# A change to a kernel

A Trainium2 kernel in raw Bass for eight cores. Each change is traced through the code before it is run; then its result is given, and at the end why.

## The inputs

From the reference program:

~~~python
D_MODEL = 1024
BATCH = 4
SEQ = 8192
DEPTH = 1
D_MIX = D_MODEL
D_CONV = D_MIX // 2
D_ATTN = D_MIX - D_CONV
ATTN_HEAD_DIM = 64
N_ATTN_HEADS = D_ATTN // ATTN_HEAD_DIM
CONV_WIDTH = 31
D_FF = -(-8 * D_MODEL // (3 * 256)) * 256
Q_BLOCK = 128
EPS = 1e-6
D_IN = 2 * D_CONV + 3 * D_ATTN + N_ATTN_HEADS
kernel_name = "hymba_conformer_fox_sandwich"
def setup_inputs(seed: int = 0) -> dict:
    key = jax.random.key(seed)
    ks = jax.random.split(key, 16)
    f32 = jnp.float32
    def nrm(k, shape, scale):
        return jax.random.normal(k, shape, f32) * scale
    def gain(k, n):
        return 1.0 + nrm(k, (DEPTH, n), 0.02)
    return {
        "x": jax.random.normal(ks[0], (BATCH, SEQ, D_MODEL), f32),
        "g_mix_pre": gain(ks[1], D_MODEL),
        "w_in": nrm(ks[2], (DEPTH, D_MODEL, D_IN), D_MODEL ** -0.5),
        "b_forget": 3.0 + nrm(ks[3], (DEPTH, N_ATTN_HEADS), 0.5),
        "conv_w": nrm(ks[4], (DEPTH, CONV_WIDTH, D_CONV), CONV_WIDTH ** -0.5),
        "conv_b": nrm(ks[5], (DEPTH, D_CONV), 0.02),
        "conv_ln_g": gain(ks[6], D_CONV),
        "conv_ln_b": nrm(ks[7], (DEPTH, D_CONV), 0.02),
        "w_out": nrm(ks[8], (DEPTH, D_MIX, D_MODEL), D_MIX ** -0.5),
        "g_mix_post": gain(ks[9], D_MODEL),
        "g_ffn_pre": gain(ks[10], D_MODEL),
        "w_gate": nrm(ks[11], (DEPTH, D_MODEL, D_FF), D_MODEL ** -0.5),
        "w_up": nrm(ks[12], (DEPTH, D_MODEL, D_FF), D_MODEL ** -0.5),
        "w_down": nrm(ks[13], (DEPTH, D_FF, D_MODEL), D_FF ** -0.5),
        "g_ffn_post": gain(ks[14], D_MODEL),
    }
~~~

## The kernel

This version passes the check below. Parts that the changes do not touch are left out, as marked.

~~~python
import numpy as np
import concourse.bass as bass
import concourse.mybir as mybir
from concourse.bass_utils import run_bass_kernel_spmd
F32 = mybir.dt.float32
BF16 = mybir.dt.bfloat16
AF = mybir.ActivationFunctionType
ALU = mybir.AluOpType
D = 1024
S = 8192
NB = 4
DCONV = 512
DATT = 512
NH = 8
CW = 31
DFF = 2816
DIN = 2568
EPS = 1e-6
CH = 512
NCH = S // CH
NOWN = NCH // 2
NBLK = S // 128
NFB = DFF // 128
NFG = NFB // 2
HALO = 32
UW = HALO + CH
WIN = CH + 28
C_VAL, C_GATE, C_Q, C_K, C_V, C_F = 0, 512, 1024, 1536, 2048, 2560
V_GPRE, V_GPOST, V_GFPRE, V_GFPOST = 0, 8, 16, 24
V_CB, V_LNG, V_LNB = 32, 36, 40
V_BF = 44
V_HG, V_HB = 76, 80
NV = 84
COMPUTE = ("pe", "act", "dve", "pool")
ALL_ENG = ("pe", "act", "dve", "pool", "sp")
class _Op:
    __slots__ = ("eng", "fn", "is_dma", "semkey", "idx", "w_eng", "w_dma", "flag", "clock", "dma_n", "seq")
class Prog:
    def __init__(self, nc, tag):
        self.nc, self.tag = nc, tag
        self.ops = {e: [] for e in ALL_ENG}
        self.last_w, self.readers = {}, {}
        self.clock = {e: {} for e in ALL_ENG}
        self.dma_ops = {}
        self.ncomp = {e: 0 for e in ALL_ENG}
        self.bufs = []
        self.ov = {}
        self.nseq = 0
    def place(self, off, size, keys):
        new = [(k, off + lo, off + hi) for k, lo, hi in keys]
        for k, lo, hi in new:
            self.ov.setdefault(k, [k])
            for k2, lo2, hi2 in self.bufs:
                if lo < hi2 and lo2 < hi:
                    self.ov[k].append(k2)
                    self.ov[k2].append(k)
        self.bufs.extend(new)
    def _record(self, eng, fn, reads, writes, is_dma, semkey):
        op = _Op()
        op.eng, op.fn, op.is_dma, op.semkey = eng, fn, is_dma, semkey
# ... lines 61 to 94 left out
        for d in op.w_eng.values():
            d.flag = True
            for kk, vv in d.clock.items():
                if clk.get(kk, 0) < vv:
# ... lines 99 to 121 left out
    def op(self, eng, fn, reads=(), writes=()):
        return self._record(eng, fn, tuple(reads), tuple(writes), False, None)
    def dma(self, q, fn, reads=(), writes=(), sem=None):
        return self._record(q, fn, tuple(reads), tuple(writes), True, sem)
    def emit(self):
        nc = self.nc
        esem = {e: nc.alloc_semaphore(name=f"{self.tag}_es_{e}") for e in COMPUTE}
        dsem = {k: nc.alloc_semaphore(name=f"{self.tag}_ds_{i}") for i, k in enumerate(self.dma_ops)}
        build_program.semnames = {f"{self.tag}_ds_{i}": str(k) for i, k in enumerate(self.dma_ops)}
        val = {}
        for e in COMPUTE:
            c = 0
            for o in self.ops[e]:
                if (not o.is_dma) and o.flag:
                    c += 1
                    val[(e, o.idx)] = c
        getter = {"pe": "tensor", "act": "scalar", "dve": "vector", "pool": "gpsimd", "sp": "sync"}
        with nc.Block() as block:
            for e in ALL_ENG:
                def body(eng, e=e):
                    for o in self.ops[e]:
                        for sk, n in o.w_dma.items():
                            eng.wait_ge(dsem[sk], 16 * n)
                        for de, d in o.w_eng.items():
                            eng.wait_ge(esem[de], val[(de, d.idx)])
                        ins = o.fn(eng)
                        if o.is_dma:
                            ins.then_inc(dsem[o.semkey], 16)
                        elif o.flag:
                            ins.then_inc(esem[e], 1)
                    if e == "sp":
                        for k, lst in self.dma_ops.items():
                            eng.wait_ge(dsem[k], 16 * len(lst))
                getattr(block, getter[e])(body)
class Rot:
    def __init__(self, n):
        self.n, self.i = n, 0
    def next(self):
        r = self.i % self.n
        self.i += 1
        return r
MM = 512 / 2400.0
NKV = 5
NPT = 4
NQ = 4
NWR = 6
def build_program():
    nc = bass.Bass("TRN2", target_bir_lowering=False)
    dt_in = lambda name, shape: nc.dram_tensor(name, shape, F32, kind="ExternalInput").ap()
# ... lines 171 to 177 left out
    wd_d = dt_in("w_down", [8, 128, NFB, 128])
    vecs_d = dt_in("vecs", [128, NV])
    cst_d = dt_in("consts", [128, 2, 128])
    cw4_d = dt_in("cw4", [128, 8, 16])
    m32_d = dt_in("m32", [128, 32])
    yT_d = nc.dram_tensor("yT", [NOWN, 128, 8, CH], F32, kind="ExternalOutput").ap()
    scr = lambda name, shape: nc.dram_tensor(name, shape, BF16).ap()
# ... lines 185 to 194 left out
    P = Prog(nc, "p")
    top = [0]
    base0 = (nc.sbuf_base + 63) // 64 * 64
    ESZ = {F32: 4, BF16: 2}
    class Buf:
        def __init__(self, name, shape, dt, parts=1, cur=top, planes=0):
            n = int(np.prod(shape[1:])) * ESZ[dt]
            off = cur[0]
            cur[0] = off + (n + 31) // 32 * 32
            self.name, self.off, self.size = name, off, n
            self.t = nc.alloc_sbuf_tensor_at("s_" + name, shape, dt, offset=base0 + off)
            self.keys = [(name, i) for i in range(planes or parts)]
            P.place(off, n, [(k, 0, n) for k in self.keys] if planes else
                    [((name, i), i * n // parts, (i + 1) * n // parts) for i in range(parts)])
        def __getitem__(self, ix):
            return self.t[ix]
    B = Buf
    vecs = B("vecs", [128, NV], F32)
    identb = B("identb", [128, 128], BF16)
    tri = B("tri", [128, 128], F32)
    ones_bf = B("ones_bf", [128, 128], BF16)
    ones_f = B("ones_f", [128, 128], F32)
    epsb = B("epsb", [128, 1], F32)
    kring = [B(f"kr{i}", [80, 1024], BF16) for i in range(NKV)]
    vring = [B(f"vr{i}", [128, 8, 65], BF16) for i in range(NKV)]
# ... lines 220 to 226 left out
    BP = lambda name, shape, dt, parts=1, planes=0: Buf(name, shape, dt, parts, pc, planes)
    winKV = BP("winKV", [128, 8, 1032], BF16, planes=2)
    winQ = BP("winQ", [128, 8, 512], BF16)
    winG = BP("winG", [128, 8, 1024], BF16)
    xs = BP("xs", [128, 8, CH], F32, parts=8)
    hT = [BP(f"hT{i}", [128, 8, CH], BF16, parts=8) for i in range(3)]
# ... lines 233 to 261 left out
    OV = lambda name, shape, dt, over, parts=1, d=0: Buf(name, shape, dt, parts, [over.off + d])
    vst = OV("vst", [128, NH, 8, 65], BF16, sqr[0])
    ust.append(OV("ust2", [128, CH], BF16, hlA, 1, 1024))
    assert hlA.off + 1024 >= vst.off + vst.size
    wout = Buf("wout", [128, 8, D], BF16, cur=[winKV.off], planes=4)
    mix = OV("mix", [128, 8, CH], F32, u4, 8)
    x1 = [OV("x1_0", [128, 8, CH], F32, xs, 8), OV("x1_1", [128, 8, CH], F32, w4, 8)]
    at = OV("at", [128, 4, CH], BF16, hT[1])
    cv = OV("cv", [128, 4, CH], BF16, hT[1], 1, 4096)
    h2 = OV("h2", [128, 8, CH], BF16, hT[0], 8)
    wr = [OV(f"wr{i}", [128, 2048], BF16, o, 1, d) for i, (o, d) in
          enumerate(((winQ, 0), (winQ, 4096), (hT[2], 0), (hT[2], 4096), (kst, 0), (qst, 0)))]
    actA = OV("actA", [128, 16, CH], BF16, winG, 16)
    actB = OV("actB", [128, 6, CH], BF16, mean, 6)
    sa = [OV(f"sa{i}", [128, CH], F32, kst, 1, 4096 + 2048 * i) for i in range(2)]
    assert acc.off == w4.off + 8192 and lrs.off == mean.off + 4096
    actT = lambda f: actA[:, f, :] if f < 16 else actB[:, f - 16, :]
# ... lines 279 to 281 left out
    pbig = nc.alloc_psum_tensor("pbig", [128, 8, 512], F32)
    pb = [pbig[:, i, :] for i in range(8)]
    fb = Rot(3)
    taken = {}
    class Bank(int):
        pass
    def bank():
        b = Bank(5 + fb.next())
        taken[int(b)] = b
        return b
    def PB(b):
        assert not isinstance(b, Bank) or taken[int(b)] is b
        return ("pb", int(b))
    V = lambda off, n=1: vecs[:, off:off + n]
    def ld(q, buf, out, in_, reads=(), sem=None, keys=None):
        keys = buf.keys if keys is None else keys
        P.dma(q, lambda e: e.dma_start(out=out, in_=in_), reads=reads, writes=keys, sem=sem or buf.name)
    def st(q, out, in_, reads, writes, sem):
        P.dma(q, lambda e: e.dma_start(out=out, in_=in_), reads=reads, writes=writes, sem=sem)
    later = []
    def defer(tag, fns, first=1, every=1):
        later.append([first, every, tag, list(fns)])
    def tick():
        for it in list(later):
            it[0] -= 1
            if it[0] <= 0 and it[3]:
                it[0] = it[1]
                it[3].pop(0)()
            if not it[3] and it in later:
                later.remove(it)
    def flush(tag):
        for it in [x for x in later if x[2] == tag]:
            while it[3]:
                it[3].pop(0)()
            if it in later:
                later.remove(it)
    def mm(out, lhsT, rhs, start, stop, reads, wkey, **kw):
        P.op("pe", lambda e: e.matmul(out, lhsT=lhsT, rhs=rhs, start=start, stop=stop, **kw), reads=reads, writes=[wkey])
    def group(nk, lhs, rhs, out, reads, b, cost=MM, step=4):
        for k in range(nk):
            mm(out, lhs(k), rhs(k), k == 0, k == nk - 1, reads(k), PB(b))
            if k % step == step - 1 and k < nk - 1:
                yield step * cost
        yield (nk - (nk - 1) // step * step) * cost
    def norm_tail(b, r, scale, ncol=CH):
        P.op("act", lambda e: e.activation(out=r[:, 0:ncol], in_=pb[b][:, 0:ncol], func=AF.Ln, bias=epsb[:, 0:1], scale=scale),
             reads=[PB(b)] + epsb.keys, writes=r.keys)
        P.op("act", lambda e: e.activation(out=r[:, 0:ncol], in_=r[:, 0:ncol], func=AF.Exp, scale=-0.5), reads=r.keys, writes=r.keys)
    sqrot, sqbusy = Rot(2), [False, False]
    def sq_pair(src, k, first, ss, bank_=None, eng="pool"):
        slot = [None]
        def one():
            if first:
                d = ss
            else:
                slot[0] = sqrot.next()
                assert not sqbusy[slot[0]]
                sqbusy[slot[0]] = True
                d = sqr[slot[0]]
            P.op("act", lambda e: e.activation(out=d[:], in_=src[:, k, :] if bank_ is None else pb[bank_][:], func=AF.Square),
                 reads=[src.keys[k] if bank_ is None else PB(bank_)], writes=d.keys)
        def two():
            if not first:
                d = sqr[slot[0]]
                sqbusy[slot[0]] = False
                P.op(eng, lambda e: e.tensor_tensor(out=ss[:], in0=ss[:], in1=d[:], op=ALU.add), reads=ss.keys + d.keys, writes=ss.keys)
        return one, two
    def sq_steps(src, n, ss, hl):
        pr = [sq_pair(src, k, k == 0, ss) for k in range(n)]
        def step(k):
            def f():
                if k > 0:
                    pr[k - 1][1]()
                if k < n:
                    pr[k][0]()
            return f
        return [step(k) for k in range(n + 1)] + [lambda: split(ss, hl)]
    def split(ss, hl, eng="pool"):
        P.op(eng, lambda e: e.tensor_copy(out=hl[:, 0, :], in_=ss[:]), reads=ss.keys, writes=[hl.keys[0]])
        P.op(eng, lambda e: e.tensor_tensor(out=hl[:, 1, :], in0=ss[:], in1=hl[:, 0, :], op=ALU.subtract),
             reads=ss.keys + [hl.keys[0]], writes=[hl.keys[1]])
    def stats(t, n, b, k0=0):
        yield from group(n, lambda k: ones_bf[:], lambda k: t[:, k0 + k, :], pb[b][:], lambda k: ones_bf.keys + [t.keys[k0 + k]], b)
# ... lines 365 to 371 left out
    def cvt_one():
        o, i_, key = cvt.pop(0)
        P.dma("pool", lambda e: e.dma_start(out=o, in_=i_), writes=[key], sem=("cvt", key[0], key[1]))
        cvt_done.add(key)
    bulk = []
    def bulk_flush(tag):
        for t in [t for t in bulk if t[0] == tag]:
            bulk.remove(t)
            t[1]()
    def x_piece(i, g, q="pool"):
        ld(q, xs, xs[:, 2 * g:2 * g + 2, :], xT_d[i, :, 2 * g:2 * g + 2, :], keys=xs.keys[2 * g:2 * g + 2], sem=("xs" + q, g))
    def load_x(i):
        for g in range(4):
            x_piece(i, g, "sp")
    def scale_by(src, goff, r, dst, k):
        return lambda: P.op("dve", lambda e: e.scalar_tensor_tensor(
            out=dst[:, k, :], in0=src[:, k, :], scalar=V(goff + k), in1=r[:], op0=ALU.mult, op1=ALU.mult),
            reads=[src.keys[k]] + vecs.keys + r.keys, writes=[dst.keys[k]])
    WK = {"k": winKV.keys[0:1], "v": winKV.keys[1:2], "q": winQ.keys, "g": winG.keys}
    def proj_T(H, W, c0, b, wk):
        yield from group(8, lambda k: W[:, k, c0:c0 + 128], lambda k: H[:, k, :], pb[b][:], lambda k: WK[wk] + [H.keys[k]], b)
    def norm_sq(i):
        flush("h")
        flush("x")
        bulk_flush("x")
        defer("sq", [lambda k=k: P.op("act", lambda e: e.activation(out=sq[:, k, :], in_=xs[:, k, :], func=AF.Square),
                                      reads=[xs.keys[k]], writes=[sq.keys[k]]) for k in range(8)])
    def norm_fin(i, nxt=NCH, every=2):
        flush("sq")
        b = bank()
        yield from stats(sq, 8, b)
        norm_tail(b, rstd, 1.0 / D)
        defer("h", [scale_by(xs, V_GPRE, rstd, hT[i % 3], k) for k in range(8)], 2, every)
        if nxt < NCH:
            defer("x", [lambda g=g: bulk.append(("x", lambda: x_piece(nxt, g))) for g in range(4)], 4 + 2 * every, 2 * every)
    def c_logits(i, bf_):
        o = 32 * (i % 2)
        P.op("dve", lambda e: e.tensor_tensor(out=zt[:, o:o + 32], in0=pb[bf_][:, 0:32], in1=V(V_BF, 32), op=ALU.add),
             reads=[PB(bf_)] + vecs.keys, writes=zt.keys)
    def c_chain(j):
        P.op("act", lambda e: e.activation(out=et[:], in_=zt[:], func=AF.Exp, scale=-1.0), reads=zt.keys, writes=et.keys)
        P.op("act", lambda e: e.activation(out=lt[:], in_=et[:], func=AF.Ln, bias=1.0, scale=1.0), reads=et.keys, writes=lt.keys)
        def part2():
            b = bank()
            mm(pb[b][:, 0:64], tri[:], lt[:], True, True, tri.keys + lt.keys, PB(b))
            mm(pb[b][:, 64:128], ones_f[:], lt[:], True, True, ones_f.keys + lt.keys, PB(b))
            P.op("dve", lambda e: e.tensor_copy(out=tot[:], in_=pb[b][:, 0:128]), reads=[PB(b)], writes=tot.keys)
        def part2a(tb):
            def f():
                P.op("pool", lambda e: e.tensor_tensor(out=cc[:, tb, :], in0=tot[:, tb * 8:tb * 8 + 8], in1=carry[:], op=ALU.add),
                     reads=tot.keys + carry.keys, writes=cc.keys)
                P.op("pool", lambda e: e.tensor_tensor(out=carry[:], in0=carry[:], in1=tot[:, 64 + tb * 8:72 + tb * 8], op=ALU.add),
                     reads=tot.keys + carry.keys, writes=carry.keys)
            return f
        f = lambda a: a[:].rearrange("p a h -> p (a h)")
        src = cm if j == 0 else cc
        def part2b():
            P.op("pool", lambda e: e.tensor_scalar(out=cs[:, 3, :], in0=f(cc), scalar1=-1.0, scalar2=None, op0=ALU.mult),
                 reads=cc.keys, writes=cs.keys)
            if j == 0:
                P.op("pool", lambda e: e.tensor_tensor(out=cm[:, 0:4, :], in0=cc[:, 0:4, :], in1=kmask[:].unsqueeze(2).to_broadcast([128, 4, NH]),
                                                       op=ALU.add), reads=cc.keys + kmask.keys, writes=cm.keys)
                P.op("pool", lambda e: e.tensor_copy(out=cm[:, 4:8, :], in_=cc[:, 4:8, :]), reads=cc.keys, writes=cm.keys)
            P.op("pool", lambda e: e.tensor_copy(out=cs[:, 0, :], in_=f(src)), reads=src.keys, writes=cs.keys)
        def part2c():
            P.op("pool", lambda e: e.tensor_tensor(out=f(c1), in0=f(src), in1=cs[:, 0, :], op=ALU.subtract),
                 reads=src.keys + cs.keys, writes=c1.keys)
            P.op("pool", lambda e: e.tensor_copy(out=cs[:, 1, :], in_=f(c1)), reads=c1.keys, writes=cs.keys)
            P.op("pool", lambda e: e.tensor_tensor(out=cs[:, 2, :], in0=f(c1), in1=cs[:, 1, :], op=ALU.subtract),
                 reads=c1.keys + cs.keys, writes=cs.keys)
        def part3():
            b = bank()
            for g in range(2):
                mm(pb[b][:, 128 * g:128 * g + 128], cs[:, 2 * g:2 * g + 2, :].rearrange("p a h -> p (a h)"), identb[:], True, True,
                   cs.keys + identb.keys, PB(b))
            P.op("dve", lambda e: e.tensor_copy(out=cst[:].rearrange("p a t -> p (a t)"), in_=pb[b][:, 0:256]), reads=[PB(b)], writes=cst.keys)
        def part4():
            flush("st")
            for a in range(3):
                st("sp", k_s[0:NH, 65 + a, j * 1024:(j + 1) * 1024].rearrange("h (b t) -> b h t", t=128),
                   cst[64 * (a % 2):64 * (a % 2) + 64, a // 2, :], cst.keys, [("c_s", j, a)], ("cst", a))
            st("sp", q_s[0:NH, 64, j * CH:(j + 1) * CH].rearrange("h (b t) -> b h t", t=128), cst[96:128, 1, :], cst.keys, [("c_s", j, 3)], ("cst", 3))
            ready[2 * j] = ready[2 * j + 1] = True
        nop = lambda: None
        defer("c", [part2, nop] + [part2a(tb) for tb in range(8)] + [part2b, part2c, nop, nop, part3, nop, nop, part4], 3)
    def conv_mm(j):
        bulk_flush("u")
        for cb in range(4):
            b = bank()
            for k in range(8):
                for r in range(4):
                    mm(pb[b][32 * r:32 * r + 32, :], w4[:, k, cb * 4 + r, :], u4[:, cb * 4 + r, 4 * k:4 * k + CH], k == 0, k == 7,
                       w4.keys + u4.keys, PB(b), tile_position=(0, 32 * r))
                if k == 3:
                    yield 16 * 0.057
            P.op("dve", lambda e, cb=cb, b=b: e.tensor_scalar(out=acc[:, cb, :], in0=pb[b][:], scalar1=V(V_CB + cb), scalar2=None, op0=ALU.add),
                 reads=[PB(b)] + vecs.keys, writes=[acc.keys[cb]])
            P.op("act", lambda e, cb=cb: e.activation(out=sq[:, 4 + cb, :], in_=acc[:, cb, :], func=AF.Square),
                 reads=[acc.keys[cb]], writes=[sq.keys[4 + cb]])
            P.op("pool", lambda e, cb=cb: e.tensor_copy(out=sq[:, cb, :], in_=acc[:, cb, :]), reads=[acc.keys[cb]], writes=[sq.keys[cb]])
            yield 16 * 0.057
    def conv_ln(j):
# ... lines 474 to 476 left out
        yield from stats(sq, 4, b2, 4)
        P.op("act", lambda e: e.activation(out=mean[:], in_=pb[b1][:], func=AF.Copy, scale=1.0 / DCONV), reads=[PB(b1)], writes=mean.keys)
        P.op("dve", lambda e: e.tensor_tensor(out=m2[:], in0=mean[:], in1=mean[:], op=ALU.mult), reads=mean.keys, writes=m2.keys)
        P.op("dve", lambda e: e.scalar_tensor_tensor(out=m2[:], in0=pb[b2][:], scalar=1.0 / DCONV, in1=m2[:], op0=ALU.mult, op1=ALU.subtract),
             reads=[PB(b2)] + m2.keys, writes=m2.keys)
        P.op("act", lambda e: e.activation(out=lrs[:], in_=m2[:], func=AF.Ln, bias=epsb[:, 0:1], scale=1.0), reads=m2.keys + epsb.keys, writes=lrs.keys)
        P.op("act", lambda e: e.activation(out=lrs[:], in_=lrs[:], func=AF.Exp, scale=-0.5), reads=lrs.keys, writes=lrs.keys)
        def steps(cb):
            A, AK = acc[:, cb, :], [acc.keys[cb]]
            L, C = m2, cvst[cb % 2]
            def one():
                P.op("dve", lambda e: e.tensor_tensor(out=A, in0=A, in1=mean[:], op=ALU.subtract), reads=AK + mean.keys, writes=AK)
                P.op("dve", lambda e: e.tensor_tensor(out=A, in0=A, in1=lrs[:], op=ALU.mult), reads=AK + lrs.keys, writes=AK)
            def two():
                P.op("act", lambda e: e.activation(out=L[:], in_=A, func=AF.Tanh, bias=V(V_HB + cb), scale=V(V_HG + cb)),
                     reads=AK + vecs.keys, writes=L.keys)
                P.op("dve", lambda e: e.tensor_scalar(out=A, in0=A, scalar1=V(V_HG + cb), scalar2=V(V_HB + cb), op0=ALU.mult, op1=ALU.add),
                     reads=AK + vecs.keys, writes=AK)
            def three():
                if cb >= 2:
                    flush("cvst")
                P.op("dve", lambda e: e.scalar_tensor_tensor(out=C[:], in0=L[:], scalar=1.0, in1=A, op0=ALU.add, op1=ALU.mult),
                     reads=AK + L.keys, writes=C.keys)
                defer("cvst", [lambda: st("sp", conv_s[cb * 128:(cb + 1) * 128, j * CH:(j + 1) * CH], C[:], C.keys,
                                          [("conv_s", j, cb)], C.name)], 3)
# ... lines 502 to 504 left out
    def glu_out(bg, bv, ncol, t, dst, dkeys, gs=None, vs=None):
        g = pb[bg][:, 0:ncol] if gs is None else gs
        v = pb[bv][:, 0:ncol] if vs is None else vs
        P.op("act", lambda e: e.activation(out=t[:, 0:ncol], in_=g, func=AF.Tanh, scale=0.5), reads=[PB(bg)], writes=t.keys)
        P.op("dve", lambda e: e.scalar_tensor_tensor(out=dst, in0=t[:, 0:ncol], scalar=1.0, in1=v, op0=ALU.add, op1=ALU.mult),
             reads=t.keys + [PB(bv)], writes=dkeys)
    HN = NOWN * HALO
    def halo_sq():
        xh, hh, sqh, uh = u4h
        defer("hq", [lambda k=k: P.op("act", lambda e: e.activation(out=sqh[:, k, :], in_=xh[:, k, :], func=AF.Square),
                                      reads=xh.keys, writes=[sqh.keys[k]]) for k in range(8)])
    def halo():
        xh, hh, sqh, uh = u4h
        flush("hq")
        b = bank()
        yield from group(8, lambda k: ones_bf[:], lambda k: sqh[:, k, :], pb[b][:, 0:HN], lambda k: ones_bf.keys + [sqh.keys[k]], b, cost=HN / 2400.0)
        norm_tail(b, lrs, 1.0 / D, HN)
        defer("hh", [lambda k=k: P.op("dve", lambda e: e.scalar_tensor_tensor(
            out=hh[:, k, :], in0=xh[:, k, :], scalar=V(V_GPRE + k), in1=lrs[:, 0:HN], op0=ALU.mult, op1=ALU.mult),
            reads=xh.keys + vecs.keys + lrs.keys, writes=[hh.keys[k]]) for k in range(8)])
    def halo_mm():
        xh, hh, sqh, uh = u4h
        flush("hh")
        for cb in range(4):
            b = bank()
            for o, c0 in ((0, C_GATE + cb * 128), (HN, C_VAL + cb * 128)):
                yield from group(8, lambda k: winG[:, k, c0:c0 + 128], lambda k: hh[:, k, :], pb[b][:, o:o + HN],
                                 lambda k: WK["g"] + [hh.keys[k]], b, cost=HN / 2400.0)
            glu_out(b, b, HN, th[cb % 2], uh[:, cb, :], uh.keys, gs=pb[b][:, 0:HN], vs=pb[b][:, HN:2 * HN])
        for cb in range(4):
            st("sp", u_s[:, cb * 128:(cb + 1) * 128, 0:HALO].rearrange("j p t -> p j t"),
               uh[:, cb, :].rearrange("p (j t) -> p j t", j=NOWN), uh.keys, [("u_h", cb)], "uh")
# ... lines 537 to 544 left out
    def p_stream():
        def wl(name, W, a, lo, hi, reads=()):
            P.dma("pool", lambda e: e.dma_start(out=W[:, :, a:a + hi - lo], in_=win_d[:, :, lo:hi]), reads=reads, writes=WK[name], sem=("win", name))
        wl("k", winKV, 0, C_K, C_V)
        for g in range(8):
            ld("sp", xs, xs[:, g:g + 1, :], xT_d[0, :, g:g + 1, :], keys=[xs.keys[g]], sem=("xs0", g))
        ld("sp", vecs, vecs[:], vecs_d)
        P.op("pool", lambda e: e.memset(ones_bf[:], 1.0), writes=ones_bf.keys)
        P.op("pool", lambda e: e.memset(epsb[:], EPS), writes=epsb.keys)
        wl("v", winKV, 512, C_V, DIN, xs.keys[3:4])
        ld("sp", tri, tri[:], cst_d[:, 1, :])
        ld("sp", kmask, kmask[:], kmask_d)
        P.op("pool", lambda e: e.memset(ones_f[:], 1.0), writes=ones_f.keys)
        P.op("dve", lambda e: e.memset(carry[:], 0.0), writes=carry.keys)
        P.op("dve", lambda e: e.memset(pt[0][:], 1.0), writes=pt[0].keys)
        P.op("dve", lambda e: e.memset(vst[:, :, :, 64:65], 1.0), writes=vst.keys)
        P.op("dve", lambda e: e.tensor_scalar(out=V(V_HG, 8), in0=V(V_LNG, 8), scalar1=0.5, scalar2=None, op0=ALU.mult),
             reads=vecs.keys, writes=vecs.keys)
        norm_sq(0)
        yield from norm_fin(0)
        flush("h")
        load_x(1)
        ld("pool", identb, identb[:], cst_d[:, 0, :])
        yield from p_kv(0)
        yield from norm_fin(1)
# ... lines 570 to 572 left out
        one = pt[0][0:96, :, :].rearrange("p a t -> p (a t)")
# ... lines 574 to 580 left out
        wl("q", winQ, 0, C_Q, C_K, hT[2].keys[7:8])
        wl("g", winG, 0, 0, C_Q, hT[2].keys[7:8])
        yield from p_kv(2)
        yield from norm_fin(3, 4, 1)
# ... lines 585 to 596 left out
    def load_u(j):
        flush("u")
        for s in range(4):
            bulk.append(("u", lambda s=s: ld("pool", u4, u4[32 * s:32 * s + 32, :, :],
                                             u_s[j, :, 1 + s:1 + s + WIN].rearrange("(g c) t -> c g t", c=32),
                                             reads=[("u_h", cb) for cb in range(4)] + [("u_s", j, cb) for cb in range(4)],
                                             sem=("u4", s), keys=[u4.keys[s]])))
    def gates(j, cb, H):
        bg = bank()
        T = th[cb % 2]
        yield from proj_T(H, winG, C_GATE + cb * 128, bg, "g")
        P.op("act", lambda e: e.activation(out=T[:], in_=pb[bg][:], func=AF.Tanh, scale=0.5), reads=[PB(bg)], writes=T.keys)
        bv = bank()
        yield from proj_T(H, winG, C_VAL + cb * 128, bv, "g")
        U = ust[cb % (2 if j == NOWN - 1 else 3)]
        P.op("dve", lambda e: e.scalar_tensor_tensor(out=U[:], in0=T[:], scalar=1.0, in1=pb[bv][:], op0=ALU.add, op1=ALU.mult),
             reads=T.keys + [PB(bv)], writes=U.keys)
        defer("u", [lambda: st("sp", u_s[j, cb * 128:(cb + 1) * 128, HALO:UW], U[:], U.keys, [("u_s", j, cb)], U.name)], 3)
    def p_kv(i):
# ... lines 616 to 627 left out
        def st_k():
            for o in range(2):
                st("sp", k_s[0:NH, 0:64, :].rearrange("(hp two) d t -> two d hp t", two=2)[o, :, :, j * 1024:(j + 1) * 1024],
                   kst[64 * o:64 * o + 64, :, :, :].rearrange("p a b t -> p a (b t)"), kst.keys, [("k_s", j, o)], ("kst", o))
# ... lines 632 to 645 left out
        def st_v():
            st("sp", v_s[:, :, 8 * j:8 * j + 8, :].rearrange("h p b d -> p h (b d)"), vst[:].rearrange("p h b d -> p h (b d)"),
               vst.keys, [("v_s", j)], "vst")
# ... lines 649 to 660 left out
        if last:
            for g in range(4):
                bulk.append(("wo", lambda g=g: ld("pool", wout, wout[:, :, 256 * g:256 * g + 256], wout_d[:, :, 256 * g:256 * g + 256],
                                                  keys=wout.keys[g:g + 1], sem=("wout", g))))
    def p_own(i):
        j, H = i // 2, hT[i % 3]
        last = i == NCH - 1
        for hp in range(4):
            b = bank()
            yield from proj_T(H, winQ, hp * 128, b, "q")
            P.op("dve", lambda e, b=b, hp=hp: e.tensor_scalar(out=qst[:, hp, :], in0=pb[b][:], scalar1=0.125, scalar2=None, op0=ALU.mult),
                 reads=[PB(b)], writes=[qst.keys[hp]])
            if hp == 0 and not last and i > 1:
                norm_sq(i + (1 if i == 3 else 2))
        def st_q():
            for o in range(2):
                st("sp", q_s[0:NH, 0:64, :].rearrange("(hp two) d t -> two d hp t", two=2)[o, :, :, j * CH:(j + 1) * CH],
                   qst[64 * o:64 * o + 64, :, :], qst.keys, [("q_s", j, o)], ("qst", o))
            q_ready[j] = True
        defer("st", [st_q], 4)
        if not last:
# ... lines 682 to 699 left out
            if i == 1:
                P.op("pool", lambda e: e.tensor_scalar(out=cwb[:], in0=cwb[:], scalar1=0.5, scalar2=None, op0=ALU.mult), reads=cwb.keys, writes=cwb.keys)
                defer("w4", [lambda q=q: P.op("pool", lambda e: e.tensor_tensor(
                    out=w4[:, q, :, :], in0=cwb[:, q, :].unsqueeze(2).to_broadcast([128, 16, 32]),
                    in1=m32[:].unsqueeze(1).to_broadcast([128, 16, 32]), op=ALU.mult), reads=cwb.keys + m32.keys, writes=w4.keys) for q in range(8)], 2, 2)
                yield from halo_mm()
        else:
# ... lines 707 to 716 left out
    def w_pump():
        while wl_next[0] < len(wseq) and wl_next[0] < w_use[0] + NWR:
            src, keys, n = wseq[wl_next[0]]
            while not cvt_done.issuperset((keys[0][0], keys[0][1], h) for h in "ab"):
                cvt_one()
            r = wr[wl_next[0] % NWR]
            ld("sp", r, r[:, 0:n], src, reads=keys)
            wl_next[0] += 1
    def resid(src, goff, X, ob):
        def f():
            T = tmp[ob % 2]
            P.op("dve", lambda e: e.tensor_tensor(out=T[:], in0=src[:, ob, :], in1=rstd[:], op=ALU.mult),
                 reads=[src.keys[ob]] + rstd.keys, writes=T.keys)
            P.op("dve", lambda e: e.scalar_tensor_tensor(out=X[:, ob, :], in0=T[:], scalar=V(goff + ob), in1=X[:, ob, :],
                                                         op0=ALU.mult, op1=ALU.add),
                 reads=T.keys + [X.keys[ob]] + vecs.keys, writes=[X.keys[ob]])
        return f
    def f_load(j):
        ld("sp", cv, cv[:], conv_s[:, j * CH:(j + 1) * CH].rearrange("(c p) t -> p c t", p=128), reads=[("conv_s", j, cb) for cb in range(4)])
        ld("sp", at, at[:], attn_s[:, j * CH:(j + 1) * CH].rearrange("(c p) t -> p c t", p=128), reads=[("attn_s", j)])
    def f_loadx(j):
        X = x1[j % 2]
        for g in range(4):
            bulk.append(("x1", lambda g=g: ld("pool", X, X[:, 2 * g:2 * g + 2, :], xT_d[2 * j + 1, :, 2 * g:2 * g + 2, :],
                                              keys=X.keys[2 * g:2 * g + 2], sem=(X.name, "i", g))))
    def A1(j, obs):
        for ob in obs:
            b = bank()
            yield from group(8, lambda k: wout[:, k, ob * 128:(ob + 1) * 128], lambda k: cv[:, k, :] if k < 4 else at[:, k - 4, :], pb[b][:],
                             lambda k: wout.keys[ob // 2:ob // 2 + 1] + (cv.keys if k < 4 else at.keys), b)
            P.op("dve", lambda e, b=b, ob=ob: e.tensor_copy(out=mix[:, ob, :], in_=pb[b][:]), reads=[PB(b)], writes=[mix.keys[ob]])
            defer("sqm", list(sq_pair(mix, ob, ob == 0, ssA)) + [lambda: split(ssA, hlA)] * (ob == 7))
    def A2(j):
        X = x1[j % 2]
        bulk_flush("x1")
        flush("sqm")
        b = bank()
        yield from stats(hlA, 2, b)
        norm_tail(b, rstd, 1.0 / D)
        defer("x1", [resid(mix, V_GPOST, X, ob) for ob in range(8)], 2, 1 if j == 0 else 2)
        defer("x1", sq_steps(X, 8, ssA, hlA), 4, 1 if j == 0 else 2)
    def A3(j):
        flush("x1")
        b = bank()
        yield from stats(hlA, 2, b)
        norm_tail(b, rstd, 1.0 / D)
        defer("h2", [scale_by(x1[j % 2], V_GFPRE, rstd, h2, k) for k in range(8)], 2)
    def up_block(Wg, Wu, f, f2):
        wv = lambda W, k: W[:, k * 256 + f2 * 128:k * 256 + f2 * 128 + 128]
        T, A = th[f % 2], sa[f % 2]
        bg = bank()
        yield from group(8, lambda k: wv(Wg, k), lambda k: h2[:, k, :], pb[bg][:], lambda k: Wg.keys + [h2.keys[k]], bg)
        P.op("act", lambda e: e.activation(out=T[:], in_=pb[bg][:], func=AF.Tanh, scale=0.5), reads=[PB(bg)], writes=T.keys)
        defer("ff", [lambda: P.op("dve", lambda e: e.scalar_tensor_tensor(out=A[:], in0=T[:], scalar=1.0, in1=pb[bg][:], op0=ALU.add, op1=ALU.mult),
                                  reads=T.keys + [PB(bg)], writes=A.keys)])
        bu = bank()
        yield from group(8, lambda k: wv(Wu, k), lambda k: h2[:, k, :], pb[bu][:], lambda k: Wu.keys + [h2.keys[k]], bu)
        P.op("dve", lambda e: e.scalar_tensor_tensor(out=actT(f), in0=A[:], scalar=0.5, in1=pb[bu][:], op0=ALU.mult, op1=ALU.mult),
             reads=A.keys + [PB(bu)], writes=[actK(f)])
    def up_group(fg):
        w_pump()
        Wg, Wu = wr[w_use[0] % NWR], wr[(w_use[0] + 1) % NWR]
        for f2 in range(2):
            yield from up_block(Wg, Wu, fg * 2 + f2, f2)
        w_use[0] += 2
        w_pump()
    def down_ob(j, ob):
        W = [wr[(w_use[0] + h) % NWR] for h in range(2)]
        b = bank()
        for h in range(2):
            for f in range(11):
                ff = h * 11 + f
                mm(pb[b][:], W[h][:, f * 128:(f + 1) * 128], actT(ff), ff == 0, ff == NFB - 1, W[h].keys + [actK(ff)], PB(b))
                if f % 4 == 3:
                    yield 4 * MM
# ... lines 792 to 794 left out
        if j == NOWN - 1:
            P.op("dve", lambda e: e.tensor_scalar(out=mix[:, ob, :], in0=pb[b][:], scalar1=V(V_GFPOST + ob), scalar2=None, op0=ALU.mult),
                 reads=[PB(b)] + vecs.keys, writes=[mix.keys[ob]])
            eng = "dve" if ob > 4 else "pool"
            defer("sqy", list(sq_pair(mix, ob, ob == 0, ssV, b, eng)) + [lambda: split(ssV, hlA, eng)] * (ob == 7))
            return
        P.op("dve", lambda e: e.tensor_copy(out=mix[:, ob, :], in_=pb[b][:]), reads=[PB(b)], writes=[mix.keys[ob]])
        defer("sqy", list(sq_pair(mix, ob, ob == 0, ssV)) + [lambda: split(ssV, hlA)] * (ob == 7))
    def N2(j):
        X = x1[j % 2]
# ... lines 805 to 808 left out
        def out(g):
            return lambda: st("sp", yT_d[j, :, 2 * g:2 * g + 2, :], X[:, 2 * g:2 * g + 2, :], X.keys[2 * g:2 * g + 2], [("y", j, g)], (X.name, g))
        if j == NOWN - 1:
            for n, ob in enumerate((0, 6, 1, 2, 7, 3, 4, 5)):
                eng, T = ("pool", sqr[n // 4]) if ob > 5 else ("dve", tmp[ob % 2])
                P.op(eng, lambda e, ob=ob, T=T: e.tensor_tensor(out=T[:], in0=mix[:, ob, :], in1=rstd[:], op=ALU.mult),
                     reads=[mix.keys[ob]] + rstd.keys, writes=T.keys)
                P.op(eng, lambda e, ob=ob, T=T: e.tensor_tensor(out=X[:, ob, :], in0=T[:], in1=X[:, ob, :], op=ALU.add),
                     reads=T.keys + [X.keys[ob]], writes=[X.keys[ob]])
            for ob in (0, 1, 2, 6, 3, 4, 7, 5):
                st("sp", yT_d[j, :, ob:ob + 1, :], X[:, ob:ob + 1, :], X.keys[ob:ob + 1], [("y", j, ob)], (X.name, "o", ob))
            return
        r = [resid(mix, V_GFPOST, X, ob) for ob in range(8)]
        defer("n2", r, 2)
        defer("n2", [out(g) for g in range(4)], 7, 2)
    def f_stream():
        yield ("need", 0)
        J = NOWN - 1
        H = hT[(NCH - 1) % 3]
# ... lines 828 to 874 left out
    def a_pump():
        while True:
            did = False
            if un[0] < len(units) and un[0] < uf[0] + NKV:
                j, h, u = units[un[0]]
                if ready[2 * u + 1] and ready[2 * j + 1]:
# ... lines 881 to 884 left out
                    un[0] += 1
                    did = True
            if qn[0] < len(heads) and qn[0] < qf[0] + NQ:
                j, h = heads[qn[0]]
                if ready[2 * j + 1] and q_ready[j]:
                    r = qring[qn[0] % NQ]
                    ld("sp", r, r[:], qf_[h * 68:h * 68 + 80, j * CH:(j + 1) * CH], reads=[("q_s", j, 0), ("q_s", j, 1), ("c_s", j, 3), ("one", 1), ("one", 3)])
                    qn[0] += 1
                    did = True
            if not did:
                return
    def tiles(j):
        t = [[(2 * p, 0, 0, 512), (2 * p + 1, 1, 0, 512)] for p in range(4 * j + 2)]
        d = 8 * j + 4
        t.append([(d, 0, 0, 512), (d + 1, 1, 128, 384), (d + 3, 1, 0, 128)])
        t.append([(d + 2, 0, 0, 256)])
        return t
    def a_stream():
        sb_, ptr = Rot(2), Rot(NPT)
        pend = []
        def qk(j, h, tl, n):
# ... lines 906 to 910 left out
            for blk, bi, c0, nc_ in tl:
                u = upos[(j, h, blk // 8)]
                kr = kring[u % NKV]
                q0 = 128 * (blk - d) if blk >= d else 0
                mm(pb[2 * s + bi][:, c0:c0 + nc_], kr[0:68, (blk % 8) * 128:(blk % 8) * 128 + 128], q[0:68, q0:q0 + nc_], True, True,
                   kr.keys + q.keys, PB(2 * s + bi))
                cost += nc_ / 2400.0
            if len(bs) == 2:
                P.op("act", lambda e: e.activation(out=p[:], in_=pbig[:, 2 * s:2 * s + 2, :], func=AF.Exp),
                     reads=[PB(2 * s), PB(2 * s + 1)], writes=p.keys)
            else:
                nc_ = tl[0][3]
                P.op("act", lambda e: e.activation(out=p[:, 0, 0:nc_], in_=pb[2 * s][:, 0:nc_], func=AF.Exp), reads=[PB(2 * s)], writes=p.keys)
            sel = lambda e, ap: e.affine_select(out=ap, in_=ap, pattern=[[1, 128]], base=0, channel_multiplier=-1, compare_op=ALU.is_ge, fill=0.0)
            for blk, bi, c0, nc_ in tl:
                if blk >= d:
                    ap = p[:, bi, c0:c0 + 128]
                    P.op("pool", lambda e, ap=ap: sel(e, ap), reads=p.keys, writes=p.keys)
            pend.append((j, h, tl, p, n))
            return cost
        def pv():
# ... lines 932 to 935 left out
            O = pb[4].rearrange("p (a b) -> p a b", a=4)
            for blk, bi, c0, nc_ in tl:
                vr = vring[upos[(j, h, blk // 8)] % NKV]
                q0 = blk - d if blk >= d else 0
                for m in range(nc_ // 128):
                    mm(O[:, q0 + m, 0:65], p[:, bi, c0 + m * 128:c0 + m * 128 + 128], vr[:, blk % 8, :], first, False,
                       p.keys + vr.keys, PB(4), skip_group_check=True)
                    first = False
                    cost += 0.033
            if n % 4 == 3 and n < 4 * j + 2:
                ufq.append([4, upos[(j, h, n // 4)] + 1])
            if n == 4 * j + 3:
                ufq.append([4, upos[(j, h, j)] + 1])
                qfq.append([4, hpos[(j, h)] + 1])
                R, T = rec[h % 2], atok[j % 2]
                P.op("dve", lambda e: e.reciprocal(out=R[:], in_=O[:, :, 64:65].rearrange("p a b -> p (a b)")), reads=[PB(4)], writes=R.keys)
                P.op("dve", lambda e: e.tensor_tensor(out=T[:, :, h * 64:(h + 1) * 64], in0=O[:, :, 0:64],
                                                      in1=R[:].unsqueeze(2).to_broadcast([128, 4, 64]), op=ALU.mult),
                     reads=[PB(4)] + R.keys, writes=T.keys)
                if h % 2 == 1:
# ... lines 956 to 964 left out
        def trans():
            for t in trq:
                t[0] -= 1
            if trq and trq[0][0] <= 0:
                _, j, c = trq.pop(0)
                T = atok[j % 2]
                b = bank()
                for tb in range(4):
                    mm(pb[b][:, tb * 128:(tb + 1) * 128], T[:, tb, c * 128:(c + 1) * 128], identb[:], True, True, T.keys + identb.keys, PB(b))
                P.op("dve", lambda e: e.tensor_copy(out=aT[:, c, :], in_=pb[b][:]), reads=[PB(b)], writes=[aT.keys[c]])
                if c == 3:
# ... lines 976 to 979 left out
        def st_a():
            for t in stq:
                t[0] -= 1
            if stq and stq[0][0] <= 0:
                j = stq.pop(0)[1]
                st("sp", attn_s[:, j * CH:(j + 1) * CH].rearrange("(c p) t -> p c t", p=128), aT[:], aT.keys, [("attn_s", j)], "aT")
                att_done[j] = True
        for j in range(NOWN):
            while not (ready[2 * j + 1] and q_ready[j]):
# ... lines 989 to 991 left out
            while fa[0] < min(t0 + 12.0, p_end[0]):
                yield None
            for h in range(NH):
                for n, tl in enumerate(tiles(j)):
                    yield qk(j, h, tl, n)
                    while len(pend) > (3 if pend[0][4] == 0 else 2):
                        c = pv()
                        st_a()
                        yield c + trans()
        while pend:
            pv()
            yield 0.26 + trans()
        while trq or stq:
            st_a()
            yield trans()
    def tile_cost(j):
        return sum(t[3] / 2400.0 + t[3] // 128 * 0.033 for tl in tiles(j) for t in tl)
    a_total = NH * sum(tile_cost(j) for j in range(NOWN)) + 32 * 0.22
    f_total = 1527.0
    A_END, R_MAX = 0.875, 1.1
    att = a_stream()
    fa = [0.0, 0.0, 0.0]
    p_end = [1e9]
    nb = [0.0, 90.0]
    def a_step():
        try:
            c = next(att)
        except StopIteration:
            return None
        if c is None:
            return None
        fa[1] += c
        return c
    def filler():
        yield from p_stream()
        p_end[0] = fa[0]
        yield from f_stream()
    for c in filler():
        if isinstance(c, tuple) and c[0] == "att":
            d = c[1]
            while d > 0:
                tick()
                s = a_step()
                if s is None:
                    break
                d -= s
                fa[2] -= s
            continue
        if isinstance(c, tuple):
            while not att_done[c[1]]:
                if a_step() is None:
                    raise RuntimeError("attention cannot proceed")
            continue
        fa[0] += c
        tick()
        t = fa[0] + fa[1]
        if bulk and t >= nb[0]:
            nb[0] = t + 3.0
            bulk.pop(0)[1]()
        elif cvt and t >= nb[0] and t >= nb[1]:
            nb[0], nb[1] = t + 3.0, t + 10.5
            cvt_one()
        rem_f = max(A_END * f_total - fa[0], 1.0)
        rate = min(R_MAX, (a_total - fa[1]) / rem_f)
        fa[2] = min(fa[2] + rate * c, 2.0)
        while fa[2] > 0:
            s = a_step()
            if s is None:
                fa[2] = 0
                break
            fa[2] -= s
    while a_step() is not None:
        pass
    while later:
        tick()
    build_program.costs = (fa[0], fa[1], a_total)
    assert not cvt
    P.emit()
    return nc
_NC_CACHE = {}
def _host_inputs(x, g_mix_pre, w_in, b_forget, conv_w, conv_b, conv_ln_g, conv_ln_b,
                 w_out, g_mix_post, g_ffn_pre, w_gate, w_up, w_down, g_ffn_post):
    f32 = np.float32
    x = np.asarray(x, f32)
    pk = lambda v, n: np.asarray(v, f32).reshape(n, 128).T
    vecs = np.zeros((128, NV), f32)
    vecs[:, V_GPRE:V_GPRE + 8] = pk(g_mix_pre[0], 8)
    vecs[:, V_GPOST:V_GPOST + 8] = pk(g_mix_post[0], 8)
    vecs[:, V_GFPRE:V_GFPRE + 8] = pk(g_ffn_pre[0], 8)
    vecs[:, V_GFPOST:V_GFPOST + 8] = pk(g_ffn_post[0], 8)
    vecs[:, V_CB:V_CB + 4] = pk(conv_b[0], 4)
    vecs[:, V_LNG:V_LNG + 4] = pk(conv_ln_g[0], 4)
    vecs[:, V_LNB:V_LNB + 4] = pk(conv_ln_b[0], 4)
    vecs[:, V_BF:V_BF + 32] = np.tile(np.asarray(b_forget[0], f32), 4)[None, :]
    cw = np.zeros((32, DCONV), f32)
    cw[1:] = np.asarray(conv_w[0], f32)
    cw4 = np.ascontiguousarray(cw.reshape(8, 4, 16, 32).transpose(1, 3, 0, 2).reshape(128, 8, 16))
    ar = np.arange(128)
    m32 = (ar[:, None] % 32 == np.arange(32)[None, :]).astype(f32)
    consts = np.ascontiguousarray(np.stack([np.eye(128, dtype=f32), (ar[:, None] <= ar[None, :]).astype(f32)], 1))
    lay_kp = lambda w: np.ascontiguousarray(np.asarray(w, f32).reshape(8, 128, -1).transpose(1, 0, 2))
    win_h = lay_kp(w_in[0])
    wout_h = lay_kp(w_out[0])
    grp = lambda w: np.ascontiguousarray(lay_kp(w).reshape(128, 8, NFG, 256).transpose(2, 0, 1, 3))
    wg_h, wu_h = grp(w_gate[0]), grp(w_up[0])
    wd_h = np.ascontiguousarray(np.asarray(w_down[0], f32).reshape(NFB, 128, 8, 128).transpose(2, 1, 0, 3))
    shared = {"w_in": win_h, "w_out": wout_h, "w_gate": wg_h, "w_up": wu_h, "w_down": wd_h,
              "vecs": vecs, "consts": consts, "cw4": cw4, "m32": m32}
    in_maps = []
    for c in range(8):
        b, p = c // 2, c % 2
        xb = x[b].reshape(NCH, CH, 8, 128).transpose(0, 3, 2, 1)
        xT = np.zeros((NCH, 128, 8, CH), f32)
        km = np.zeros((128, 4), f32)
        if p == 1:
            xT[:] = xb
        else:
            xT[1:] = xb[:NCH - 1]
            km[:] = -30000.0
        m = dict(shared)
        m["xT"] = xT
        m["xh"] = np.ascontiguousarray(xT[0::2, :, :, CH - HALO:].transpose(1, 2, 0, 3).reshape(128, 8, NOWN * HALO))
        m["kmask"] = km
        in_maps.append(m)
    return in_maps
def kernel(**inputs):
    if "nc" not in _NC_CACHE:
        _NC_CACHE["nc"] = build_program()
    nc = _NC_CACHE["nc"]
    in_maps = _host_inputs(**inputs)
    res = run_bass_kernel_spmd(nc, in_maps, core_ids=list(range(8)))
    out = np.zeros((NB, S, D), np.float32)
    for c in range(8):
        b, p = c // 2, c % 2
        yT = np.asarray(res.results[c]["yT"], np.float32)
        y = yT.transpose(0, 3, 2, 1).reshape(NOWN, CH, D)
        ov = out[b].reshape(NCH, CH, D)
        ov[p::2] = y
    return out
~~~

## The check

Each version is built for the chip and then run in the instruction-level simulator with its race detector on. The run must end, and the outputs must be finite and agree with the reference within bounds. A version can fail by a data race, a semaphore race, a deadlock, NaN or inf, wrong values, a read of memory that it has not written, or a refusal by the build. The simulator fills memory that was never written with NaN and refuses most reads of bytes that still belong to an earlier tile. The race detector takes semaphore waits and drains, with what follows from them, as order. Queue order serves between TensorE's matmuls and transposes, except in the row-tile case below; on another engine it does not order a compute instruction's write after an earlier compute instruction's read, whatever the distance. It also counts as data races, when nothing orders them, two engines on one PSUM bank and 32-partition quadrant, reads included; two matmuls from different row tiles of one tiling mode into one bank and quadrant; and two Pool instructions in which different Q7 cores both read or both write the same 16 partitions, the cores being counted from each operand's start partition. A wait on an engine's compute instruction covers its earlier compute instructions. Most reads of SBUF or PSUM bytes last written under another tensor's name are refused, padding included.

## Change 1, to the kernel above

~~~diff
--- before.py
+++ after.py
@@ -1064,6 +1064,99 @@
         pass
     while later:
         tick()
+    mbw = OV("mbw", [128, 2048], BF16, winG)
+    mbf = OV("mbf", [128, 2048], F32, winG, 1, 4096)
+    mbo = OV("mbo", [128, 2048], BF16, mix)
+    mbg = OV("mbg", [128, 2048], F32, mix, 1, 4096)
+    P.op("dve", lambda e: e.memset(mbw[:], 0.01), writes=mbw.keys)
+    P.op("dve", lambda e: e.memset(mbf[:], 0.01), writes=mbf.keys)
+    P.op("dve", lambda e: e.memset(mbg[:], 0.01), writes=mbg.keys)
+    P.op("dve", lambda e: e.memset(mbo[:], 0.01), writes=mbo.keys)
+    PK = [("pb", i) for i in range(8)]
+    nrot = [0]
+    def full(n=4, w=512):
+        for _ in range(n):
+            i = nrot[0] = nrot[0] + 1
+            mm(pb[4 + i % 4][:, 0:w], mbw[:, 128 * (i % 4):128 * (i % 4) + 128], mbw[:, 512:512 + w], True, True, mbw.keys, PK[4 + i % 4])
+    def pair(n=1, w=512, banks=4):
+        for _ in range(n):
+            i = nrot[0] = nrot[0] + 1
+            for t in range(2):
+                bk = (2 * i + t) % banks
+                mm(pb[bk][:, 0:w], mbw[64 * t:64 * t + 64, 128 * (i % 4):128 * (i % 4) + 128], mbw[64 * t:64 * t + 64, 512:512 + w], True, True,
+                   mbw.keys, PK[bk], tile_position=(64 * t, 0))
+    def sngl(n=4, k=64):
+        for _ in range(n):
+            i = nrot[0] = nrot[0] + 1
+            mm(pb[i % 4][:], mbw[0:k, 128 * (i % 4):128 * (i % 4) + 128], mbw[0:k, 512:1024], True, True, mbw.keys, PK[i % 4])
+    full(60)
+    for n in (1, 2, 4):
+        for _ in range(6):
+            full(4)
+            pair(n)
+    full(8)
+    pair(16)
+    for _ in range(4):
+        full(4)
+        pair(8, 65)
+    for _ in range(4):
+        full(4)
+        sngl(4, 64)
+    for _ in range(4):
+        full(4)
+        sngl(4, 68)
+    for _ in range(4):
+        full(4)
+        pair(8, 65)
+        pair(2)
+        pair(8, 65)
+    full(8)
+    for i in range(8):
+        mm(pb[i][:], mbw[:, 0:128], mbw[:, 512:1024], True, True, mbw.keys, PK[i])
+    A = lambda o, i, f, r, w, **kw: P.op("act", lambda e: e.activation(out=o, in_=i, func=f, **kw), reads=r, writes=w)
+    pf = pbig[:].rearrange("p a b -> p (a b)")
+    for _ in range(3):
+        for n in (512, 1024, 1536, 2048):
+            A(mbo[:, 0:n], pf[:, 0:n], AF.Exp, PK[0:4], mbo.keys)
+    for _ in range(3):
+        A(mbo[:, 0:1024], pf[:, 0:1024], AF.Exp, PK[0:4] + epsb.keys, mbo.keys, bias=epsb[:, 0:1])
+        A(mbo[:, 0:512], mbf[:, 0:512], AF.Square, mbf.keys, mbo.keys)
+        A(mbo[:, 0:1024], mbf[:, 0:1024], AF.Square, mbf.keys, mbo.keys)
+        A(mbg[:, 0:512], mbf[:, 0:512], AF.Square, mbf.keys, mbg.keys)
+        A(mbo[:, 0:512], mbw[:, 0:512], AF.Square, mbw.keys, mbo.keys)
+        A(mbo[:, 0:512], pf[:, 0:512], AF.Tanh, PK[0:1], mbo.keys)
+        A(mbg[:, 0:512], pf[:, 0:512], AF.Copy, PK[0:1], mbg.keys)
+        A(mbo[:, 0:512], pf[:, 0:512], AF.Copy, PK[0:1], mbo.keys)
+    TT = lambda eng, o, a, b, r, w, op=ALU.mult: P.op(eng, lambda e: e.tensor_tensor(out=o, in0=a, in1=b, op=op), reads=r, writes=w)
+    CP = lambda eng, o, a, r, w: P.op(eng, lambda e: e.tensor_copy(out=o, in_=a), reads=r, writes=w)
+    STT = lambda eng, o, a, s_, b, r, w: P.op(eng, lambda e: e.scalar_tensor_tensor(out=o, in0=a, scalar=s_, in1=b, op0=ALU.mult, op1=ALU.mult), reads=r, writes=w)
+    TS = lambda eng, o, a, r, w: P.op(eng, lambda e: e.tensor_scalar(out=o, in0=a, scalar1=V(V_CB), scalar2=V(V_LNG), op0=ALU.mult, op1=ALU.add), reads=r + vecs.keys, writes=w)
+    O4 = pb[4].rearrange("p (a b) -> p a b", a=4)
+    for _ in range(3):
+        CP("dve", mbg[:, 0:512], pf[:, 0:512], PK[0:1], mbg.keys)
+        CP("dve", mbo[:, 0:512], pf[:, 0:512], PK[0:1], mbo.keys)
+        CP("dve", mbo[:, 0:1024], pf[:, 0:1024], PK[0:2], mbo.keys)
+        TT("dve", mbg[:, 0:512], mbf[:, 0:512], mbf[:, 512:1024], mbf.keys, mbg.keys)
+        TT("dve", mbo[:, 0:512], mbw[:, 0:512], mbw[:, 512:1024], mbw.keys, mbo.keys)
+        TT("dve", mbo[:, 0:128], mbw[:, 0:128], mbw[:, 512:640], mbw.keys, mbo.keys)
+        TT("dve", mbo[:, 0:512], mbf[:, 0:512], mbw[:, 512:1024], mbf.keys + mbw.keys, mbo.keys)
+        TT("dve", mbo[:, 0:512], pf[:, 0:512], mbw[:, 512:1024], PK[0:1] + mbw.keys, mbo.keys)
+        STT("dve", mbo[:, 0:512], mbw[:, 0:512], V(V_CB), pf[:, 0:512], PK[0:1] + mbw.keys + vecs.keys, mbo.keys)
+        STT("dve", mbo[:, 0:512], mbf[:, 0:512], V(V_CB), mbf[:, 512:1024], mbf.keys + vecs.keys, mbo.keys)
+        STT("dve", mbo[:, 0:512], mbw[:, 0:512], V(V_CB), mbw[:, 512:1024], mbw.keys + vecs.keys, mbo.keys)
+        TS("dve", mbo[:, 0:512], mbw[:, 0:512], mbw.keys, mbo.keys)
+        TS("dve", mbo[:, 0:512], mbf[:, 0:512], mbf.keys, mbo.keys)
+        TT("dve", mbg[:, 0:260].rearrange("p (a b) -> p a b", a=4), O4[:, :, 0:65], mbf[:, 0:4].unsqueeze(2).to_broadcast([128, 4, 65]), PK[4:5] + mbf.keys, mbg.keys)
+        TT("dve", mbo[:, 0:520].rearrange("p (a b) -> p a b", a=8), mbw[:, 0:520].rearrange("p (a b) -> p a b", a=8), mbf[:, 0:8].unsqueeze(2).to_broadcast([128, 8, 65]), mbw.keys + mbf.keys, mbo.keys)
+    for _ in range(3):
+        TT("pool", mbg[:, 0:512], mbf[:, 0:512], mbf[:, 512:1024], mbf.keys, mbg.keys)
+        TT("pool", mbo[:, 0:512], mbw[:, 0:512], mbw[:, 512:1024], mbw.keys, mbo.keys)
+        TT("pool", mbo[:, 0:512], mbf[:, 0:512], mbf[:, 512:1024], mbf.keys, mbo.keys)
+        TS("pool", mbo[:, 0:512], mbf[:, 0:512], mbf.keys, mbo.keys)
+        TS("pool", mbo[:, 0:512], mbw[:, 0:512], mbw.keys, mbo.keys)
+        CP("pool", mbo[:, 0:512], mbf[:, 0:512], mbf.keys, mbo.keys)
+        CP("pool", mbo[:, 0:512], mbw[:, 0:512], mbw.keys, mbo.keys)
+        TT("pool", mbo[:, 0:520].rearrange("p (a b) -> p a b", a=8), mbw[:, 0:520].rearrange("p (a b) -> p a b", a=8), mbf[:, 0:8].unsqueeze(2).to_broadcast([128, 8, 65]), mbw.keys + mbf.keys, mbo.keys)
     build_program.costs = (fa[0], fa[1], a_total)
     assert not cvt
     P.emit()
~~~

### Trace

1. One hunk, appended after the last `tick()` and before `P.emit()`:
- Four overlays: `mbw` (bf16, on `winG`, offset 0), `mbf` (fp32, `winG` + 4096), `mbo` (bf16, on `mix`), `mbg` (fp32, `mix` + 4096), each with a VectorE memset to 0.01.
- Helpers `full` (banks 4–7), `pair` (banks 0–3, `tile_position=(64 * t, 0)`), `sngl` (banks 0–3, 64 or 68 rows), their call sequence, then eight matmuls over banks 0–7.
- ScalarE activations from `pf`, `mbf`, `mbw` into `mbo`, `mbg`.
- VectorE copies and arithmetic on banks 0, 1, 4 and the overlays.
- Pool arithmetic on the overlays.
- No new semaphore, no DMA, no write to `yT_d`.

2. The part of `_record` that turns keys into waits is mostly left out and is not guessed at. The printed `mm` records `writes=[wkey]`, and `emit` waits on the ops in `w_eng`.

3. Space and overlap. `winG` is 8 × 1024 × 2 = 16384 bytes; `mbw` takes 0–4096 and `mbf` 4096–12288. `mix` is 8 × 512 × 4 = 16384 bytes; `mbo` and `mbg` take the same offsets. Do they collide with live data? `OV` passes its own cursor `[over.off + d]`, so nothing grows. `P.place` appends each new key to the overlap lists of the keys it covers, `actA` and `mix` among them. The last chunk's output lives in `x1[1]`, which lies over `w4`, and the four overlays stay off it as far as the printed layout goes.

4. First writers. All four memsets cover the whole tensor (`mbw[:]` and so on) before any read under that name. The loop `for i in range(8)` writes all 512 columns of every bank on 128 partitions, so `pf[:, 0:2048]` and `O4[:, :, 0:65]` read written PSUM.

5. Values. Each full matmul gives 128 × 0.01 × 0.01 = 0.0128; `Exp` gives about 1.013. All later products are finite, and none reaches an output.

6. Matmul shapes. `full`: lhsT [128,128], rhs [128,512], one bank. `pair`: both operands start at partition `64 * t`, which matches `tile_position=(64 * t, 0)`, and the output starts at partition 0, which matches column 0. That is the matching rule in the Trainium skill, "TensorE: Matmul & The Clock Gate". `sngl(4, 68)` has the row count of the `kr[0:68, ...]` matmul and starts at partition 0. Every matmul has `start=True`, so each overwrites.

7. Banks of `pair`, with `bk = (2 * i + t) % 4`. After `full(60)`, `nrot` = 60.
- n = 1: `full(4)` takes i = 61..64, the pair has i = 65: tile 0 → bank 2, tile 1 → bank 3. Next pair i = 70: banks 0 and 1. The sixth, i = 90: banks 0 and 1.
- n = 2: i = 95, 96: banks 2, 3, then 0, 1.
- n = 4: `nrot` = 126, full 127..130, pairs i = 131..134: banks (2,3), (0,1), (2,3), (0,1).
- `pair(16)`: `nrot` = 174, `full(8)` to 182, i = 183..198, the same alternation.
Since 2i is even, tile 0 always lands on bank 0 or 2 and tile 1 on bank 1 or 3. Within `pair`, two row tiles never share a bank.

8. First meeting with other matmuls on banks 0–3. The attention `qk` matmuls wrote `pb[2 * s + bi]` with 68 rows, a full-height tile. ScalarE read those banks under `PB(2 * s)`, the same tuple as `PK[i]`, so the first pair write to each bank is a keyed write after another engine's read. `full` stays on banks 4–7 throughout.

9. `sngl(4, 64)`. The four rounds of `full(4)`, `pair(8, 65)` end at i = 246. The last round's `pair(8, 65)` has i = 239..246; tile 1 last writes bank 3 at i = 245 and bank 1 at i = 246, columns 0:65, all 128 partitions. Then `full(4)` takes i = 247..250 on banks 7, 4, 5, 6. `sngl` takes i = 251..254 with `pb[i % 4]`: banks 3, 0, 1, 2. Its operands are `mbw[0:64, ...]`: 64 rows from partition 0, 128 output partitions, the same tile shape as `pair`'s tile 0.

10. Does bank 3 now get writes from two row tiles of one mode? The pair matmul at i = 245, t = 1, is row tile 64 into bank 3; the `sngl` matmul at i = 251 is row tile 0 into bank 3, all four quadrants, columns 0:512 over 0:65. The Trainium skill, "PSUM — Partial Sum Buffer", says different row tiles may not use one bank at the same time and leaves the synchronization to software. The check's own rule excepts row tiles from TensorE queue order.

11. What could order them? Between the two stand pair i = 246 and four full matmuls, all TensorE, on other banks. They read only `mbw.keys`, waited for long before; no other engine touches banks 0–7 between `full(60)` and the activations, so no cross-engine wait arises in this stretch. `PK[3]` links the two matmuls as write after write on the same engine; the printed code carries no row-tile distinction in its keys, since `mm` passes `tile_position` only through `**kw` to the instruction. Only a TensorE wait on its own semaphore from the left-out lines would order them, and no printed line shows one. The same holds for bank 1, i = 246 against i = 253.

12. Two things could soften this: the four full-height matmuls in between may count as order through a change of tiling mode, and a matmul without `tile_position` may be classed as another mode. The Trainium skill does not say that a mode change drains the array. The stated sources of order are waits and drains, and the printed stretch has neither.

13. The reverse case follows. `sngl(4, 64)` ends at i = 278 (275..278: banks 3, 0, 1, 2). `sngl(4, 68)` then overwrites the four banks with full-height tiles, i = 283..310, and pair i = 315 writes bank 3 from row tile 64. That is a second, weaker candidate behind the 68-row writes.

14. ScalarE. `Exp` over `pf[:, 0:2048]` spans four banks, inside the 4K PSUM free size, and reads list `PK[0:4]`. `bias=epsb[:, 0:1]` is a [128,1] fp32 pointer. Outputs go to SBUF.

15. VectorE. Every op has at most one PSUM input; all SBUF inputs start at partition 0, so no quadrant mismatch. 260 = 4 × 65 and 520 = 8 × 65 match the broadcasts. ScalarE and VectorE both read bank 0: the first `CP` into `mbg` follows the ScalarE `Copy` into `mbg`, but the last ScalarE op reads bank 0 again into `mbo` after that. A wait through `mbg` covers only the earlier op, so the first `CP` may overlap that last read unless `_record` orders PSUM readers across engines. This is a later candidate of the same class.

16. Pool. All operands are SBUF and start at partition 0, so each core keeps its own 16 partitions; both `TS` scalars are fp32 columns of `vecs`.

17. Weighing. Build legality, written memory and output values close. Two unordered PSUM accesses remain: row tile 0 against row tile 64 on bank 3 at i = 251, met first and present on every schedule, then the ScalarE and VectorE reads of bank 0. The forecast is a data race; a pass needs both to be closed by unseen lines. The appended code is a timing exercise, but the kernel's result is meant to stay right.

Verdict before the run: it fails with a data race (chance of passing: 35 in 100).

### Result

The version failed with a data race.

~~~text
PsumBankConflict: PSUM bank conflict (core 0): PE WRITE(pbig) and the earlier PE WRITE(pbig) both use PSUM bank 3, partitions 0-31, and nothing orders them: the earlier instruction is PE instruction #20006 and engine PE is only synchronized with PE instructions through #19672. PSUM collision: two Tensor Engine matmuls from different row tiles (stationary operands at SBUF partitions 64 and 0, tiling mode 64x128) write the same PSUM bank quadrant (partitions 0-127 and 0-127) without ordering. The PE array runs different row tiles of one tiling mode concurrently; on trn2 this is NRT error 1004 (PSUM_COLLISION) at 4 or more fp32 columns per matmul and silently wrong sums at 1-2 columns.
Prior Instruction I-23305 :  PE Matmult out=[dt.float32@pbig_set+1536:[[4096, 128], [1, 65]]] in=[dt.bfloat16@s_mbw_138_set+131584:[[2048, 64], [1, 65]], dt.bfloat16@s_mbw_138_set+131200:[[2048, 64], [1, 128]]] start_tensor_calc=True stop_tensor_calc=True tile_size=(64, 128) tile_position=(64, 0) 
Current Instruction I-23312 :  PE Matmult out=[dt.float32@pbig_set+1536:[[4096, 128], [1, 512]]] in=[dt.bfloat16@s_mbw_138_set+512:[[2048, 64], [1, 512]], dt.bfloat16@s_mbw_138_set+384:[[2048, 64], [1, 128]]] start_tensor_calc=True stop_tensor_calc=True tile_size=(64, 128) tile_position=(0, 0) 
~~~

## Trying a fix

Step 10 found it: I-23305 is the pair write at i = 245 (rows from partition 64, 65 columns, offset 1536 = bank 3), I-23312 the `sngl(4, 64)` write at i = 251. Mending the bank choice in `sngl` covers bank 1 and pair i = 315 too.

~~~diff
--- before.py
+++ after.py
@@ -1089,5 +1089,6 @@
         for _ in range(n):
             i = nrot[0] = nrot[0] + 1
-            mm(pb[i % 4][:], mbw[0:k, 128 * (i % 4):128 * (i % 4) + 128], mbw[0:k, 512:1024], True, True, mbw.keys, PK[i % 4])
+            bk = 2 * (i % 2)
+            mm(pb[bk][:], mbw[0:k, 128 * (i % 4):128 * (i % 4) + 128], mbw[0:k, 512:1024], True, True, mbw.keys, PK[bk])
     full(60)
     for n in (1, 2, 4):
~~~

Row tile 0 now writes only banks 0 and 2, row tile 64 only banks 1 and 3, in either order of the helpers. The eight closing matmuls still fill every bank. The unordered ScalarE and VectorE reads of bank 0 may remain; but the last chunk's `down_ob` has the same pattern on its bank, VectorE then ScalarE, and passes, so the left-out lines likely order PSUM readers. That makes a pass likely. Chance of passing: 84 in 100.

The patched version passed the check.

The run confirms that giving row tiles 0 and 64 separate banks removes the reported conflict, and no second fault showed; the patched version was not run on a chip. The patch cures the fault without a wait. It gives up `sngl`'s turn over four banks, for the 68-row calls too, which no message named. The forecast's ordering of PSUM readers remains a guess at left-out lines. The parity in `pair` holds only while `banks` stays even.

## Why change 1 failed

The deciding rule comes from the message and from the Trainium skill, "PSUM — Partial Sum Buffer": two row tiles of one tiling mode may not write one bank and quadrant unordered. Before the change no printed matmul took its operands from a start partition other than 0.

Both sources give error 1004 for an overlap on trn2. Four full-height 512-column matmuls lie between the two writes, and whether they would overlap on a chip is not settled here (not run).

The trace in hindsight. Steps 9 to 11 decided it; their counts (245, 246, 247..250, 251) hold.

Step 17 is false in "Two unordered PSUM accesses remain": the ScalarE and VectorE reads of bank 0 from step 15 stand unchanged in the patched version, which passes, so the left-out part of `_record` likely orders them. Only the row-tile kind remains, on bank 3 and, by step 11, on bank 1.

Step 12's doubts are settled for the checker: the full-height matmuls give no order, and `sngl` without `tile_position` is classed 64x128 at (0, 0). Step 13's candidate is absent from the patched version, where `sngl` avoids banks 1 and 3; it was not tested by itself. Steps 8, 11 and 15 rested on left-out lines of `_record`.

To carry over. When added code issues matmuls from more than one row tile, list for each PSUM bank and 32-partition quadrant which row tiles of the same mode write it, across all helpers, counting a 64-row matmul from partition 0 without `tile_position` as row tile 0. Check that each bank and quadrant has one such row tile per mode, or a wait or drain between the writes of different ones.
